# A change to a kernel

A Trainium2 kernel in raw Bass. Each change is traced through the code before it is run; then its result is given, and at the end why.

## The inputs

From the reference program:

~~~python
D_MODEL = 1024
BATCH = 1
SEQ = 512
DEPTH = 2
HEAD_DIM = 64
FOX_HEADS = (3 * D_MODEL) // (8 * HEAD_DIM)
FOX_WIDTH = FOX_HEADS * HEAD_DIM
DIFF_QK_DIM = 32
DIFF_V_DIM = 2 * DIFF_QK_DIM
DIFF_HEADS = D_MODEL // (4 * DIFF_V_DIM)
DIFF_WIDTH = DIFF_HEADS * DIFF_V_DIM
SGU_HEAD_DIM = 64
SGU_WIDTH = D_MODEL - FOX_WIDTH - DIFF_WIDTH
SGU_HEADS = SGU_WIDTH // SGU_HEAD_DIM
CHUNK = 128
Q_BLOCK = 128
IN_COLS = 3 * FOX_WIDTH + FOX_HEADS + 3 * DIFF_WIDTH + 2 * SGU_WIDTH
D_FF = 2816
ALPHA = (2 * DEPTH) ** 0.25
BETA = (8 * DEPTH) ** -0.25
LN_EPS = 1e-5
NEG_INF = -1e30
kernel_name = 'hybrid_fox_diff_sgu_macaron_deepnorm'
_drawn_inputs = setup_inputs
def setup_inputs(seed: int = 0) -> dict:
    key = jax.random.key(seed)
    ks = jax.random.split(key, 32)
    L, D, F = DEPTH, D_MODEL, D_FF
    def nrm(k, shape, scale):
        return jax.random.normal(k, shape, jnp.float32) * scale
    def gain(k, shape):
        return 1.0 + nrm(k, shape, 0.02)
    return {
        'x': nrm(ks[0], (BATCH, SEQ, D), 1.0),
        'ffn_a_w_gate': nrm(ks[1], (L, D, F), D ** -0.5),
        'ffn_a_w_up': nrm(ks[2], (L, D, F), D ** -0.5),
        'ffn_a_w_down': nrm(ks[3], (L, F, D), BETA * F ** -0.5),
        'norm_a_g': gain(ks[4], (L, D)),
        'norm_a_b': nrm(ks[5], (L, D), 0.02),
        'w_in': nrm(ks[6], (L, D, IN_COLS), D ** -0.5),
        'fox_f_bias': jax.random.uniform(ks[7], (L, FOX_HEADS), jnp.float32, 1.0, 4.0),
        'diff_lambda_q1': nrm(ks[8], (L, DIFF_QK_DIM), 0.1),
        'diff_lambda_k1': nrm(ks[9], (L, DIFF_QK_DIM), 0.1),
        'diff_lambda_q2': nrm(ks[10], (L, DIFF_QK_DIM), 0.1),
        'diff_lambda_k2': nrm(ks[11], (L, DIFF_QK_DIM), 0.1),
        'diff_norm_g': gain(ks[12], (L, DIFF_WIDTH)),
        'sgu_norm_g': gain(ks[13], (L, SGU_WIDTH)),
        'sgu_norm_b': nrm(ks[14], (L, SGU_WIDTH), 0.02),
        'sgu_w_s': nrm(ks[15], (L, SGU_HEADS, CHUNK, CHUNK), CHUNK ** -0.5),
        'sgu_b_s': 1.0 + nrm(ks[16], (L, SGU_HEADS, CHUNK), 0.1),
        'w_out': nrm(ks[17], (L, D, D), BETA * D ** -0.5),
        'norm_m_g': gain(ks[18], (L, D)),
        'norm_m_b': nrm(ks[19], (L, D), 0.02),
        'ffn_b_w_gate': nrm(ks[20], (L, D, F), D ** -0.5),
        'ffn_b_w_up': nrm(ks[21], (L, D, F), D ** -0.5),
        'ffn_b_w_down': nrm(ks[22], (L, F, D), BETA * F ** -0.5),
        'norm_b_g': gain(ks[23], (L, D)),
        'norm_b_b': nrm(ks[24], (L, D), 0.02),
    }
def setup_inputs(seed=0):
    import zlib
    import numpy as np
    out = dict(_drawn_inputs(seed))
    spreads = {}
    factors = {'diff_lambda_q1': 2.923,
     'diff_lambda_k1': 7.174,
     'diff_lambda_q2': 3.924,
     'diff_lambda_k2': 3.282,
     'diff_norm_g': 22.378,
     'sgu_norm_g': 32.903,
     'sgu_norm_b': 33.629,
     'sgu_b_s': 2.892}
    for name, (base, spread) in spreads.items():
        noise = np.random.default_rng([zlib.crc32(name.encode()), seed]).standard_normal(out[name].shape)
        drawn = base * np.exp(spread * noise) if base else spread * noise
        out[name] = __import__('jax').numpy.asarray(drawn.astype(out[name].dtype))
    for name, factor in factors.items():
        out[name] = (out[name] * factor).astype(out[name].dtype)
    return out
~~~

## The kernel

This version passes the check below. Parts that the changes do not touch are left out, as marked.

~~~python
from contextlib import ExitStack
import math
import numpy as np
import concourse.bass as bass
from concourse import mybir
ALU = mybir.AluOpType
ACT = mybir.ActivationFunctionType
F32 = mybir.dt.float32
F32R = mybir.dt.float32r
BF16 = mybir.dt.bfloat16
AX = mybir.AxisListType
P = 128
L = 2
D = 1024
S = 512
F = 2816
NT = S // P
NC = D // P
NPAIR = F // P // 2
HD = 64
FOX_H, DIFF_H, SGU_H = 6, 4, 6
FOX_W, DIFF_W, SGU_W = FOX_H * HD, DIFF_H * HD, SGU_H * HD
FOX_P, DIFF_P = FOX_H // 2, DIFF_H // 2
ALPHA = (2 * L) ** 0.25
EPS = 1e-5
NEG = -1e30
SLOPES = [2.0 ** (-8.0 * (h + 1) / DIFF_H) for h in range(DIFF_H)]
LAM_INIT = [0.8 - 0.6 * math.exp(-0.3 * l) for l in range(L)]
C_FQ, C_FK, C_FV, C_FF = 0, FOX_W, 2 * FOX_W, 3 * FOX_W
C_DQ = C_FF + FOX_H
C_DK, C_DV, C_Z = C_DQ + DIFF_W, C_DQ + 2 * DIFF_W, C_DQ + 3 * DIFF_W
NAT_COLS = [C_Z, C_Z + 256, C_Z + 512, C_FV, C_FV + 256, C_DV]
NPROJ = len(NAT_COLS) // 2
F_AT = C_FF - NAT_COLS[4]
SLOT = 2 * D
BODIES = FOX_P + DIFF_P
A_FFN, A_NAT, A_QK, A_WO, A_FFN2, A_ALL = (int(x) for x in np.cumsum([0, NPAIR, NPROJ, BODIES, 1, NPAIR]))
B_FFN, B_NAT, B_WO, B_FFN2, B_ALL = (int(x) for x in np.cumsum([0, NPAIR, NPROJ, 2, NPAIR]))
D_FFN, D_WO, D_FFN2, D_ALL = (int(x) for x in np.cumsum([0, NPAIR, 1, NPAIR]))
AU_FFN2, AU_ALL = A_WO, A_ALL - 1
BU_FFN2, BU_ALL = B_WO, B_ALL - 2
Y_WO, Y_FFN2, Y_ALL = NPAIR, NPAIR + 1, 2 * NPAIR + 1
STEPS = 2 * NT
FILL = (3, 3)
EARLY = [(0, "B", 0), (1, "B", D), (2, "A", 0), (5, "A", D), (6, "D", 0), (7, "D", D)]
LATE = [3, 4]
AMONG = 5
HALF = S // 2
HALF_BANKS = [(2, 3, 4, 5), (6, 7, 4, 5)]
def build(nc, x_in, a_w, b_w, d_w, gb_row, gb_col, mix_row, mix_col, ws_in, lamv, out):
    ctx = ExitStack()
    with ctx:
        def sb(name, shape, dt=F32):
            return ctx.enter_context(nc.sbuf_tensor(name, shape, dt))
        def sem(name):
            return ctx.enter_context(nc.semaphore(name))
        bank = [ctx.enter_context(nc.psum_tensor(f"bank{i}", [P, 512], F32)) for i in range(8)]
# ... lines 58 to 62 left out
        res = sb("res", [P, NT, D])
# ... lines 64 to 81 left out
        half = sb("half", [P, 4 * DIFF_H])
        brow = sb("brow", [P, S], F32R)
        sel = sb("sel", [P, 2, P], F32R)
        st = sb("st", [P, NT, 2, 6])
        mv = sb("mv", [P, NT, 2])
# ... lines 87 to 118 left out
        lo_ok = {s: sem(f"lo_ok_{s}") for s in "ABD"}
        used = {s: sem(f"used_{s}") for s in "AB"}
# ... lines 121 to 138 left out
        silu_ok = {s: sem(f"silu_ok_{s}") for s in "AB"}
        h32_ok = {s: sem(f"h32_ok_{s}") for s in "AB"}
        hhi_ok = {s: sem(f"hhi_ok_{s}") for s in "AB"}
        h_ok = {s: sem(f"h_ok_{s}") for s in "AB"}
        y_done = sem("y_done")
        y_free = sem("y_free")
        st_ok = sem("st_ok")
        mv_ok = sem("mv_ok")
# ... lines 147 to 151 left out
        nat_free = {s: sem(f"nat_free_{s}") for s in "AB"}
# ... lines 153 to 182 left out
        yt_ok = sem("yt_ok")
        wo_done = sem("wo_done")
        wo_free = sem("wo_free")
# ... lines 186 to 223 left out
        hhi = {"A": hl[:, 0, :], "B": hl[:, 2, :]}
        hlo = {"A": hl[:, 1, :], "B": hl[:, 3, :]}
# ... lines 226 to 232 left out
        Y_DIFF, Y_SGU = FOX_W, FOX_W + DIFF_W
# ... lines 234 to 237 left out
            def fill(s, n):
                if isinstance(n, int) and n == 0:
                    sp.dma_start(raw[s][:, :], w_in_dram[s][0, :, :]).then_inc(landed[s], 16)
                    return
                sp.wait_ge(lo_ok[s], n)
                sp.dma_start(raw[s][:, :], w_in_dram[s][bass.ds(n, 1), :, :].rearrange("a p n -> (a p) n")).then_inc(landed[s], 16)
            def norm_columns(q):
                sp.dma_start(gbc[:, :, :], gb_col[bass.ds(q, 1), :, :, :].rearrange("a p g c -> (a p) g c")).then_inc(gbc_landed, 16)
            def norm_rows(q):
                sp.dma_start(gbr[:, :, :], gb_row[bass.ds(q, 1), :, :].broadcast_to([P, 2, D])).then_inc(gbr_landed, 16)
            def norm_params(q):
                norm_columns(q)
                norm_rows(q)
            def ffn(l, f):
                a0 = l * A_ALL + (A_FFN2 if f else A_FFN)
                b0 = l * B_ALL + (B_FFN2 if f else B_FFN)
                with sp.Fori(0, NPAIR - 1) as i:
                    fill("A", a0 + i + 1)
                    fill("B", b0 + i + 1)
                    fill("D", l * D_ALL + f * D_FFN2 + i + 1)
                fill("A", a0 + NPAIR)
                q = 3 * l + 2 * f
                sp.wait_ge(x32_ok, (q + 1) * 2 * NC)
                sp.wait_ge(res_ok, q + 1)
                norm_params(q + 1)
# ... lines 263 to 301 left out
        def _(pool):
            g = nc.gpsimd
            n = 0
            def done(ins):
                nonlocal n
                n += 1
                ins.then_inc(const_ok, 1)
# ... lines 309 to 348 left out
            def wait_here():
                g.tensor_tensor(idle[:, 1:2], eps[:, :], eps[:, :], ALU.add)
            def scale_gain(q):
                pool.wait_ge(gbr_landed, 16 * q + 16)
                for w in range(2):
                    g.tensor_tensor(gbr[:, w, :], gbr[:, w, :], alpha[:, :].broadcast_to([P, D]), ALU.mult).then_inc(rs_step, 1)
            def residual(l, j):
# ... lines 356 to 360 left out
                for t in range(NT):
                    g.tensor_tensor(res[:, t, :], nat[:, t, :], gbr[:, 0, :], ALU.mult).then_inc(rs_step, 1)
                for t in range(NT):
                    pool.wait_ge(rs_step, s0 + 3 + t)
# ... lines 365 to 367 left out
            def root(v, out_, in_, step, k, ready, n_):
                g.tensor_tensor(v, in_, eps[:, :].broadcast_to([P, n_]), ALU.add).then_inc(step, 1)
                pool.wait_ge(step, k)
                g.tensor_tensor(out_, v, half[:, 0:n_], ALU.pow).then_inc(ready, 1)
            def norm(l, j):
                q = 3 * l + j
                for h in range(NT):
                    t = slice(h, h + 1)
                    pool.wait_ge(mv_ok, NT * q + h + 1)
                    root(ve[:, t], rstd[:, t], mv[:, t, 1], ve_ok, NT * q + h + 1, rstd_ok, 1)
                    pool.wait_ge(rstd_ok, NT * q + h + 5)
                    g.tensor_tensor(nmr0[:, t], mv[:, t, 0], rstd[:, t], ALU.mult).then_inc(nmr_step, 1)
                    pool.wait_ge(nmr_step, NT * q + h + 1)
                    g.tensor_tensor(nmr[:, t], nmr0[:, t], mone[:, :], ALU.mult).then_inc(nmr_ok, 1)
            pool.wait_ge(x_landed, 16)
            wait_here()
            with pool.Fori(0, L) as l:
# ... lines 385 to 399 left out
                        g.tensor_tensor(wlo["A"][:, c], raw["A"][:, c], whi["A"][:, c].bitcast(F32),
                                        ALU.subtract).then_inc(done_, 1)
# ... lines 402 to 407 left out
                g.tensor_tensor(wlo["A"][:, :], raw["A"][:, :], whi["A"][:, :].bitcast(F32),
                                ALU.subtract).then_inc(lo_ok["A"], 1)
                norm(l, 1)
                residual(l, 2)
# ... lines 412 to 415 left out
            pool.wait_ge(fin_pool, 1)
            g.tensor_tensor(nat[:, 0, :], nat[:, 0, :], gbr[:, 1, :], ALU.add).then_inc(fin_pool, 1)
        @block.scalar
        def _(act):
            a = nc.scalar
            def split(s, n):
                act.wait_ge(landed[s], n * 16 + 16)
                a.activation(whi[s][:, :], raw[s][:, :], ACT.Copy).then_inc(hi_ok[s], 1)
            def split_half(n, h, step):
                if h == 0:
                    act.wait_ge(landed["A"], n * 16 + 16)
                t = slice(h * D, h * D + D)
                a.activation(whi["A"][:, t], raw["A"][:, t], ACT.Copy).then_inc(step, 1)
            def turn_z(q, b_fill):
                act.wait_ge(gbc_landed, 16 * q + 16)
                for h in range(2):
                    for c in range(NC):
                        act.wait_ge(turned, q * NC + h * NT + c // 2 + 1)
                        if h == 1:
                            act.wait_ge(x_ok, q * 2 * NC + c + 1)
                        b = bank[HALF_BANKS[h][c // 2]]
                        a.activation(x32[c], b[:, (c % 2) * HALF:(c % 2) * HALF + HALF], ACT.Identity, bias=gbc[:, 1, c:c + 1],
                                     scale=gbc[:, 0, c:c + 1]).then_inc(x32_ok, 1)
                    if h == 0:
                        act.wait_ge(x2_landed, 16)
                        normalise(q, (2,))
                        split("B", b_fill)
            def normalise(q, tiles):
                for t in tiles:
                    act.wait_ge(nmr_ok, NT * q + t + 1)
                    a.activation(nat[:, t, :], res[:, t, :], ACT.Identity, bias=nmr[:, t:t + 1],
                                 scale=rstd[:, t:t + 1]).then_inc(za_ok, 1)
            def ffn(l, f):
                turn_z(3 * l + 2 * f, l * B_ALL + f * B_FFN2)
                def pair(i, last):
                    it = l * 2 * NPAIR + f * NPAIR + i
                    y = l * Y_ALL + f * Y_FFN2 + i
                    act.wait_ge(y_done, y * 8)
                    split("D", l * D_ALL + f * D_FFN2 + i)
                    act.wait_ge(used["A"], l * AU_ALL + f * AU_FFN2 + i + 1)
                    a.activation(silu["A"], bank[0][:, :], ACT.Silu).then_inc(silu_ok["A"], 1)
                    split("A", l * A_ALL + f * A_FFN2 + i + 1)
                    act.wait_ge(h32_ok["A"], it + 1)
                    a.activation(hhi["A"], h32["A"], ACT.Copy).then_inc(hhi_ok["A"], 1)
                    act.wait_ge(used["B"], l * BU_ALL + f * BU_FFN2 + i + 1)
                    for h in range(2):
                        a.activation(silu["B"][:, h * 256:h * 256 + 256], bank[2][:, h * 256:h * 256 + 256],
                                     ACT.Silu).then_inc(silu_ok["B"], 1)
                    for h in range(2):
                        act.wait_ge(h32_ok["B"], it * 2 + h + 1)
                        a.activation(hhi["B"][:, h * 256:h * 256 + 256], h32["B"][:, h * 256:h * 256 + 256],
                                     ACT.Copy).then_inc(hhi_ok["B"], 1)
                    if not last:
                        split("B", l * B_ALL + f * B_FFN2 + i + 1)
                with act.Fori(0, NPAIR - 1) as i:
                    pair(i, False)
                pair(NPAIR - 1, True)
                normalise(3 * l + 2 * f + 1, (0, 1))
            act.wait_ge(lam_step, 2)
            a.activation(lame[:, :, :], lams[:, :, :], ACT.Exp).then_inc(lame_ok, 1)
            act.wait_ge(pos_ok, 2)
            split("A", 0)
            with act.Fori(0, L) as l:
                ffn(l, 0)
                turn_z(3 * l + 1, l * B_ALL + B_NAT)
                for j in range(NPROJ):
                    for s in "AB":
                        k = 2 * j + (s == "B")
                        if s == "A":
                            act.wait_ge(used["A"], l * AU_ALL + A_NAT + j + 1)
                        else:
                            act.wait_ge(used["B"], l * BU_ALL + B_NAT + j + 1)
                        if s == "A":
                            split(s, l * A_ALL + A_NAT + j + 1)
# ... lines 490 to 520 left out
                split("B", l * B_ALL + B_WO)
                act.wait_ge(y_done, (l * Y_ALL + Y_WO) * 8)
                split("D", l * D_ALL + D_WO)
                def query(body, b):
                    act.wait_ge(q_done, body + 1)
                    a.activation(qhi, bank[6][:, :], ACT.Copy, scale=qscale[:, bass.ds(b, 1)]).then_inc(qhi_ok, 1)
                def key(b):
                    act.wait_ge(used["A"], l * AU_ALL + A_QK + b + 1)
                    a.activation(khi, bank[7][:, :], ACT.Copy).then_inc(khi_ok, 1)
                def heads(b, d, carry, last):
                    body = l * BODIES + b
                    K = body * STEPS
                    maps = 1 if d is None else 2
                    KD = None if d is None else (l * DIFF_P + d) * STEPS
                    def exp(k):
                        for m in range(maps):
                            act.wait_ge(max_ok[m], (K if m == 0 else KD) + k + 1)
                            if k >= 2 or carry:
                                act.wait_ge(pt_done, K + k - 1)
                            w = (k % NT + 1) * P
                            i = 2 * (k % 2) + m
                            a.activation(s32[:, i, 0:w], bank[i][:, 0:w], ACT.Exp, bias=negm[:, i:i + 1],
                                         accum_out=rsum[:, i:i + 1]).then_inc(exp_ok[m], 1)
                    def p_hi(k):
                        w = (k % NT + 1) * P
                        act.wait_ge(pt_done, K + k + 1)
                        if k >= 2 or carry:
                            act.wait_ge(pv_done, K + k - 1)
                        a.activation(pthi[k % 2][:, 0:w], bank[4 + k % 2][:, 0:w], ACT.Copy).then_inc(pthi_ok, 1)
# ... lines 550 to 575 left out
                def y_hi(i):
                    act.wait_ge(yt_done, l * NC + i + 1)
                    c = ([e[0] for e in EARLY] + LATE)[i]
                    b = 6 + i % 2 if i < len(EARLY) else i - len(EARLY)
                    a.activation(xhi[:, c, :], bank[b][:, :], ACT.Copy).then_inc(ythi_ok, 1)
# ... lines 581 to 597 left out
        def _(pe):
            t_ = nc.tensor
            def product(out_, pairs, start=True, stop=True, check=False):
                n = 3 * len(pairs)
                k = 0
                for (shi, slo), (mhi, mlo) in pairs:
                    for a_, b_ in ((shi, mhi), (shi, mlo), (slo, mhi)):
                        k += 1
                        ins = t_.matmul(out_, a_, b_, start=(start and k == 1), stop=(stop and k == n), skip_group_check=check)
                return ins
            def w(s, lo, n):
                return whi[s][:, lo:lo + n], wlo[s][:, lo:lo + n]
            def x(c, lo=0, n=S):
                return xhi[:, c, lo:lo + n], xlo[:, c, lo:lo + n]
            def turn_z(q, h, y):
                for t in range(2):
                    if h == 0:
                        pe.wait_ge(za_ok, 3 * q + t + 1)
                    elif t == 0:
                        pe.wait_ge(za_ok, 3 * q + 3)
                    else:
                        pe.wait_ge(zd_ok, q + 1)
                    for i in range(NT):
                        b = HALF_BANKS[h][i]
                        if t == 0 and (b >= 6 or h == 0 and b >= 4):
                            pe.wait_ge(y_free, y * 8 + b - 3)
                        elif t == 0 and h == 1:
                            pe.wait_ge(x32_ok, q * 2 * NC + 2 * i + 2)
                        for c in (2 * i, 2 * i + 1):
                            lo = (c % 2) * HALF + t * P
                            ins = t_.transpose(bank[b][:, lo:lo + P], nat[:, 2 * h + t, c * P:c * P + P], ident[:, :])
                        if t == 1:
                            ins.then_inc(turned, 1)
            def first(q, y, n, chunk):
                for h in range(2):
                    if h == 0:
                        turn_z(q, 0, y)
                        pe.wait_ge(lo_ok["A"], n + 1)
                    for c in range(NC):
                        if h == 0 and c == NC - 2:
                            turn_z(q, 1, y)
                        pe.wait_ge(x_ok, q * 2 * NC + h * NC + c + 1)
                        ins = chunk(h, c)
                ins.then_inc(used["A"], 1)
            def outputs(y, parts, bank_free=None):
                def part(o, n):
                    stat, slot, off, _ = parts[n]
                    t, hf = divmod(o, 2)
                    if n == 0:
                        pe.wait_ge(y_free, y * 8 + o + 1)
                        if bank_free and o < 4:
                            bank_free(4 + o)
                    ins = product(bank[4 + o % 4][:, :], [(stat(t), w(slot, off + hf * 512, 512))],
                                  start=(n == 0), stop=(n == 1))
                    if n == 1:
                        ins.then_inc(y_done, 1)
                for n in range(2):
                    parts[n][3](0)
                    for o in range(4):
                        part(o, n)
                for n in range(2):
                    parts[n][3](1)
                for o in range(4, 8):
                    part(o, 0)
                    part(o, 1)
            def ffn(l, f):
                def gate_up(s, i, halved=False):
                    n = l * A_ALL + f * A_FFN2 + i if s == "A" else l * B_ALL + f * B_FFN2 + i
                    it = l * 2 * NPAIR + f * NPAIR + i
                    b = 0 if s == "A" else 2
                    def chunk(h, c):
                        lo, n_ = (0, S) if h is None else (h * HALF, HALF)
                        for g in range(2):
                            ins = product(bank[b + g][:, lo:lo + n_], [(w(s, (g * NC + c) * P, P), x(c, lo, n_))],
                                          start=(c == 0), stop=(c == NC - 1))
                        return ins
                    pe.wait_ge(h32_ok[s], it if s == "A" else it * 2)
                    if halved:
                        first(3 * l + 2 * f, l * Y_ALL + f * Y_FFN2, n, chunk)
                    else:
                        pe.wait_ge(lo_ok[s], n + 1)
                        for c in range(NC):
                            ins = chunk(None, c)
                        ins.then_inc(used[s], 1)
                def down(i):
                    it = l * 2 * NPAIR + f * NPAIR + i
                    pe.wait_ge(lo_ok["D"], l * D_ALL + f * D_FFN2 + i + 1)
                    waits = {"A": lambda r: pe.wait_ge(h_ok["A"], it + 1) if r == 0 else None,
                             "B": lambda r: pe.wait_ge(h_ok["B"], it * 2 + r + 1)}
                    outputs(l * Y_ALL + f * Y_FFN2 + i,
                            [(lambda t, s=s: (hhi[s][:, t * P:t * P + P], hlo[s][:, t * P:t * P + P]), "D", k * D, waits[s])
                             for k, s in enumerate("AB")])
                gate_up("A", 0, True)
                with pe.Fori(0, NPAIR - 1) as i:
                    gate_up("B", i)
                    down(i)
                    gate_up("A", i + 1)
                gate_up("B", NPAIR - 1)
                down(NPAIR - 1)
            def project(l, b):
                n = l * A_ALL + A_QK + b
                for g in range(2):
                    if g == 0 and not (isinstance(b, int) and b == 0):
                        pe.wait_ge(qw_ok, l * BODIES + b)
                    else:
                        pe.wait_ge(lo_ok["A"], n + 1)
                    k = 0
                    for c in range(NC):
                        (shi, slo), (mhi, mlo) = w("A", (g * NC + c) * P, P), x(c)
                        for a_, b_ in ((shi, mhi), (shi, mlo), (slo, mhi)):
                            k += 1
                            ins = t_.matmul(bank[6 + g][:, :], a_, b_, start=(k == 1), stop=(k == 3 * NC))
                            if k == 3 * NC:
                                ins.then_inc(*((used["A"], 1) if g else (q_done, 1)))
                            yield
            def turn_y(l, i):
                early = i < len(EARLY)
                c = EARLY[i][0] if early else LATE[i - len(EARLY)]
                if early and i >= 2:
                    pe.wait_ge(yt_ok, l * NC + i - 1)
                b = 6 + i % 2 if early else i - len(EARLY)
                for t in range(NT):
                    ins = t_.transpose(bank[b][:, t * P:t * P + P], nat[:, t, c * P:c * P + P], ident[:, :])
                ins.then_inc(yt_done, 1)
            def early_output(l, u, parts):
                t, hf = divmod(u, 2)
                for n in parts:
                    c, s, off = EARLY[n]
                    if n == 0 and u >= 2:
                        pe.wait_ge(wo_free, l * 8 + u - 1)
                    ins = product(bank[6 + u % 2][:, :], [(x(c, t * P, P), w(s, off + hf * 512, 512))],
                                  start=(n == 0), stop=(n == len(EARLY) - 1))
                if n == len(EARLY) - 1:
                    ins.then_inc(wo_done, 1)
            def early(l):
                for i in range(len(EARLY)):
                    turn_y(l, i)
                    yield
                pe.wait_ge(yt_ok, l * NC + len(EARLY))
                pe.wait_ge(lo_ok["A"], l * A_ALL + A_WO + 1)
                pe.wait_ge(lo_ok["B"], l * B_ALL + B_WO + 1)
                pe.wait_ge(lo_ok["D"], l * D_ALL + D_WO + 1)
                for u in range(AMONG):
                    for h in range(2):
                        early_output(l, u, range(3 * h, 3 * h + 3))
                        yield
            def heads(l, b, d, carry, last):
                body = l * BODIES + b
                K = body * STEPS
                maps = 1 if d is None else 2
                KD = None if d is None else (l * DIFF_P + d) * STEPS
                rows = HD // maps
                def scores(k):
                    hh, t = divmod(k, NT)
                    n_ = (t + 1) * P
                    for m in range(maps):
                        i = 2 * (k % 2) + m
                        if k >= 2 or (carry and (m == 0 or d > 0)):
                            pe.wait_ge(exp_ok[m], (K if m == 0 else KD) + k - 1)
                        r = hh * HD + m * rows
                        product(bank[i][:, 0:n_], [((qhi[r:r + rows, t * P:t * P + P], qlo[r:r + rows, t * P:t * P + P]),
                                                    (khi[r:r + rows, 0:n_], klo[r:r + rows, 0:n_]))], stop=False)
                        t_.matmul(bank[i][:, 0:n_], sel[0:65, hh, :], brow[0:65, 0:n_], start=False, stop=False)
                        t_.matmul(bank[i][:, t * P:n_], identb[:, :], maskb[:, :], start=False, stop=True).then_inc(s_done[m], 1)
# ... lines 762 to 774 left out
                def values(k):
                    hh, t = divmod(k % STEPS, NT)
                    pe.wait_ge(pt_ok, K + k + 1)
                    vc = (b - 1 if k < 0 else b) * 2 * HD + hh * HD
                    both = bank[4 + k % 2][:, 0:2 * HD].rearrange("p (a n) -> p a n", a=2)
                    for e in range(t + 1):
                        t_.matmul(both, pthi[k % 2][:, e * P:e * P + P], vals[:, e, :, bass.ds(vc, HD)],
                                  start=(e == 0), stop=(e == t), skip_group_check=True)
                        ins = t_.matmul(both[:, 0, :], ptlo[k % 2][:, e * P:e * P + P], vhi[:, e, bass.ds(vc, HD)],
                                        start=False, stop=(e == t), skip_group_check=True)
                    ins.then_inc(pv_done, 1)
                between = early(l) if last else project(l, b + 1)
                def fill(i):
                    for _ in range(1 if last else FILL[i]):
                        next(between, None)
# ... lines 790 to 824 left out
            with pe.Fori(0, L) as l:
                ffn(l, 0)
                def natural(s, j, halved=False):
                    def chunk(h, c):
                        for t in range(NT) if h is None else (2 * h, 2 * h + 1):
                            ins = product(bank[t + (4 if s == "B" else 0)][:, 0:256], [(x(c, t * P, P), w(s, c * 256, 256))],
                                          start=(c == 0), stop=(c == NC - 1))
                        return ins
                    n = (l * A_ALL + A_NAT if s == "A" else l * B_ALL + B_NAT) + j
                    pe.wait_ge(nat_free[s], l * NT * NPROJ + j * NT)
                    if halved:
                        first(3 * l + 1, l * Y_ALL + NPAIR, n, chunk)
                    else:
                        pe.wait_ge(lo_ok[s], n + 1)
                        for c in range(NC):
                            ins = chunk(None, c)
                        ins.then_inc(used[s], 1)
                natural("A", 0, True)
# ... lines 843 to 875 left out
                pe.wait_ge(y_ok, l + 1)
                for i in range(len(LATE)):
                    turn_y(l, len(EARLY) + i)
                early_output(l, 7, range(2, len(EARLY)))
                pe.wait_ge(lo_ok["B"], l * B_ALL + B_WO + 2)
                pe.wait_ge(o_ok, (l + 1) * BODIES * STEPS)
                outputs(l * Y_ALL + Y_WO,
                        [(lambda t, c=c: x(c, t * P, P), "B", k * D,
                          lambda r, k=k: pe.wait_ge(yt_ok, l * NC + len(EARLY) + k + 1) if r == 0 else None)
                         for k, c in enumerate(LATE)],
                        lambda b: pe.wait_ge(wo_free, l * 8 + b + 1) if b >= 6 else None)
                ffn(l, 1)
        @block.vector
        def _(dve):
            v = nc.vector
            def f32(ap):
                return ap.bitcast(F32)
            def split(s, n):
                dve.wait_ge(hi_ok[s], n + 1)
                v.tensor_tensor(wlo[s][:, :], raw[s][:, :], f32(whi[s][:, :]), ALU.subtract).then_inc(lo_ok[s], 1)
            def half_chunk(q, h, c):
                n = q * 2 * NC + h * NC + c
                t = slice(h * HALF, h * HALF + HALF)
                if c < NC:
                    dve.wait_ge(x32_ok, n + 1)
                    v.tensor_copy(xhi[:, c, t], x32[c]).then_inc(xhi_ok, 1)
                if c >= 1:
                    dve.wait_ge(xhi_ok, n)
                    v.tensor_tensor(xlo[:, c - 1, t], x32[c - 1], f32(xhi[:, c - 1, t]), ALU.subtract).then_inc(x_ok, 1)
            def turn(q, b_fill, begun):
                for h in range(2):
                    for c in range(begun if h == 0 else 0, NC + 1):
                        half_chunk(q, h, c)
                        if h == 0 and c == (5 if begun else 4):
                            dve.wait_ge(rstd_ok, NT * q + NT)
                            dve.wait_ge(x2_landed, 16)
                            last = NT - 1
                            v.tensor_scalar(nat[:, last, :], res[:, last, :], mv[:, last, 0:1], rstd[:, last:last + 1],
                                            ALU.subtract, ALU.mult).then_inc(zd_ok, 1)
                    if h == 0:
                        split("B", b_fill)
            def accumulate(o, b, scale, step):
                t, hf = divmod(o, 2)
                r = res[:, t, hf * 512:hf * 512 + 512]
                v.scalar_tensor_tensor(out=r, in0=bank[b][:, :], scalar=scale, in1=r,
                                       op0=ALU.mult, op1=ALU.add).then_inc(step, 1)
            def add(y, o, scale):
                dve.wait_ge(y_done, y * 8 + o + 1)
                accumulate(o, 4 + o % 4, scale, y_free)
            def add_outputs(y, scale):
                dve.wait_ge(y_free, y * 8 + 4)
                for o in range(8):
                    add(y, o, scale)
            def last_outputs(l, j, y, scale):
                q = 3 * l + j
                dve.wait_ge(y_free, y * 8 + 4)
                for half in range(2):
                    for i in range(5):
                        if i < 4:
                            add(y, 4 * half + i, scale)
                        if i >= 1:
                            o = 4 * half + i - 1
                            if half == 1 and i >= 3 and j < 2:
                                for c in (0, 1, 2) if i == 3 else (3,):
                                    half_chunk(q + 1, 0, c)
                            t, hf = divmod(o, 2)
                            dve.wait_ge(y_free, y * 8 + 4 + o + 1)
                            v.bn_stats(st[:, t, hf, :], res[:, t, hf * 512:hf * 512 + 512]).then_inc(st_ok, 1)
                            if hf == 1:
                                dve.wait_ge(st_ok, q * 8 + o + 1)
                                wait_here(6 + t)
                                v.bn_aggr(mv[:, t, :], st[:, t, :, :].rearrange("p a n -> p (a n)")).then_inc(mv_ok, 1)
            def ffn(l, f):
                turn(3 * l + 2 * f, l * B_ALL + f * B_FFN2, 4 * f)
                def pair(i):
                    it = l * 2 * NPAIR + f * NPAIR + i
                    split("D", l * D_ALL + f * D_FFN2 + i)
                    dve.wait_ge(silu_ok["A"], it + 1)
                    dve.wait_ge(hhi_ok["A"], it)
                    v.tensor_tensor(h32["A"], silu["A"], bank[1][:, :], ALU.mult).then_inc(h32_ok["A"], 1)
                    split("A", l * A_ALL + f * A_FFN2 + i + 1)
                    dve.wait_ge(hhi_ok["A"], it + 1)
                    v.tensor_tensor(hlo["A"], h32["A"], f32(hhi["A"]), ALU.subtract).then_inc(h_ok["A"], 1)
                    for h in range(2):
                        t = slice(h * 256, h * 256 + 256)
                        dve.wait_ge(silu_ok["B"], it * 2 + h + 1)
                        v.tensor_tensor(h32["B"][:, t], silu["B"][:, t], bank[3][:, t], ALU.mult).then_inc(h32_ok["B"], 1)
                    for h in range(2):
                        t = slice(h * 256, h * 256 + 256)
                        dve.wait_ge(hhi_ok["B"], it * 2 + h + 1)
                        v.tensor_tensor(hlo["B"][:, t], h32["B"][:, t], f32(hhi["B"][:, t]), ALU.subtract).then_inc(h_ok["B"], 1)
                with dve.Fori(0, NPAIR - 1) as i:
                    pair(i)
                    dve.wait_ge(res_ok, 3 * l + 2 * f + 1)
                    add_outputs(l * Y_ALL + f * Y_FFN2 + i, 0.5)
                    split("B", l * B_ALL + f * B_FFN2 + i + 1)
                pair(NPAIR - 1)
                last_outputs(l, 2 * f, l * Y_ALL + f * Y_FFN2 + NPAIR - 1, 0.5)
            def wait_here(i):
                v.memset(idle[0:1, i:i + 1], 0.0)
            for b in range(4):
                v.memset(free[0:1, b:b + 1], 0.0).then_inc(y_free, 1)
            for b in range(2):
                v.memset(free[0:1, 4 + b:5 + b], 0.0).then_inc(za_ok, 1)
            dve.wait_ge(lam_landed, 16)
            v.tensor_tensor(lamp[:, :, :, 0, :], lamp[:, :, :, 0, :], lamp[:, :, :, 1, :], ALU.mult).then_inc(lam_step, 1)
            dve.wait_ge(lam_step, 1)
            v.tensor_reduce(lams[:, :, :], lamp[:, :, :, 0, :], AX.X, ALU.add).then_inc(lam_step, 1)
            dve.wait_ge(lame_ok, 1)
            v.tensor_tensor(nlam[:, :], lame[:, :, 1], lame[:, :, 0], ALU.subtract).then_inc(lam_step, 1)
# ... lines 986 to 992 left out
            with dve.Fori(0, L) as l:
# ... lines 994 to 996 left out
                v.tensor_copy(nlam1[:, :], nlam[:, bass.ds(l, 1)]).then_inc(nlam1_ok, 1)
                v.tensor_scalar(diff_g, diff_g, olam[:, bass.ds(l, 1)], None, ALU.mult).then_inc(dgs_ok, 1)
                split("A", l * A_ALL + A_NAT + 1)
                split("B", l * B_ALL + B_NAT + 1)
# ... lines 1001 to 1003 left out
                for t in range(NT):
                    v.bn_stats(gst[:, t, :], nat[:, t, 0:SGU_W]).then_inc(gst_ok, 1)
                dve.wait_ge(gst_ok, l * NT + NT)
                wait_here(4)
                for t in range(NT):
                    v.bn_aggr(gmv[:, t, :], gst[:, t, :]).then_inc(gmv_ok, 1)
                dve.wait_ge(wshi_ok, l + 1)
                v.tensor_tensor(wslo, wsr, f32(wshi), ALU.subtract).then_inc(wslo_ok, 1)
                def values(k):
                    s = "AB"[k % 2]
                    lo, n = ((0, 256), (256, FOX_W - 256), (FOX_W, DIFF_W))[k - 3]
                    for t in range(NT):
                        src = bank[t + (4 if s == "B" else 0)]
                        dve.wait_ge(vhi_ok, l * 3 * NT + (k - 3) * NT + t + 1)
                        if k == 4:
                            v.tensor_tensor(flog[:, t, :], src[:, F_AT:F_AT + FOX_H], f_bias, ALU.add).then_inc(f_ok, 1)
                        v.tensor_tensor(vlo[:, t, lo:lo + n], src[:, 0:n], f32(vhi[:, t, lo:lo + n]),
                                        ALU.subtract).then_inc(nat_free[s], 1)
# ... lines 1022 to 1030 left out
                for t in range(NT):
                    dve.wait_ge(gg_ok, l * NT + t + 1)
                    v.tensor_tensor(nat[:, t, 0:SGU_W], nat[:, t, 0:SGU_W], sgu_b, ALU.add).then_inc(gb_ok, 1)
                values(4)
                dve.wait_ge(f_ok, l * NT + NT)
# ... lines 1036 to 1056 left out
                def query(body, b):
                    v.tensor_copy(sel[0:65, :, :], selall[0:65, bass.ds(b * 2, 2)].broadcast_to([65, 2, P])).then_inc(qk_ok, 1)
                    dve.wait_ge(qhi_ok, body + 1)
                    v.scalar_tensor_tensor(out=qlo, in0=bank[6][:, :], scalar=qscale[:, bass.ds(b, 1)], in1=f32(qhi),
                                           op0=ALU.mult, op1=ALU.subtract).then_inc(qk_ok, 1)
                def key(body):
                    dve.wait_ge(khi_ok, body + 1)
                    v.tensor_tensor(klo, bank[7][:, :], f32(khi), ALU.subtract).then_inc(qk_ok, 1)
                def y_lo(i):
                    dve.wait_ge(ythi_ok, l * NC + i + 1)
                    c = ([e[0] for e in EARLY] + LATE)[i]
                    b = 6 + i % 2 if i < len(EARLY) else i - len(EARLY)
                    v.tensor_tensor(xlo[:, c, :], bank[b][:, :], f32(xhi[:, c, :]), ALU.subtract).then_inc(yt_ok, 1)
                def early_add(u):
                    if u == 0:
                        dve.wait_ge(res_ok, 3 * l + 2)
                    dve.wait_ge(wo_done, l * 8 + u + 1)
                    accumulate(u, 6 + u % 2, 1.0, wo_free)
# ... lines 1075 to 1099 left out
                def heads(b, d, carry, last):
                    body = l * BODIES + b
                    K = body * STEPS
                    maps = 1 if d is None else 2
                    KD = None if d is None else (l * DIFF_P + d) * STEPS
                    def row_max(k):
                        w_ = (k % NT + 1) * P
                        for m in range(maps):
                            i = 2 * (k % 2) + m
                            dve.wait_ge(s_done[m], (K if m == 0 else KD) + k + 1)
                            v.tensor_reduce(negm[:, i:i + 1], bank[i][:, 0:w_], AX.X, ALU.max,
                                            negate=True).then_inc(max_ok[m], 1)
                    def inverse(k):
                        dve.wait_ge(exp_ok[0], K + k + 1)
                        i = 2 * (k % 2)
                        j = k % STEPS
                        v.reciprocal(rinv[:, j, 0:1], rsum[:, i:i + 1]).then_inc(rinv_ok, 1)
                    def mix(k):
                        i = 2 * (k % 2)
                        dve.wait_ge(exp_ok[0], K + k + 1)
                        dve.wait_ge(exp_ok[1], KD + k + 1)
                        v.reciprocal(rinv[:, k, :], rsum[:, i:i + 2]).then_inc(rinv_ok, 1)
                        dve.wait_ge(rinv_ok, K + k + 1)
                        v.scalar_tensor_tensor(out=wlam[:, k:k + 1], in0=rinv[:, k, 1:2], scalar=rsum[:, i:i + 1],
                                               in1=nlam1[:, :], op0=ALU.mult, op1=ALU.mult).then_inc(wlam_ok, 1)
                        dve.wait_ge(wlam_ok, KD + k + 1)
                        w_ = (k % NT + 1) * P
                        v.scalar_tensor_tensor(out=s32[:, i, 0:w_], in0=s32[:, i + 1, 0:w_], scalar=wlam[:, k:k + 1],
                                               in1=s32[:, i, 0:w_], op0=ALU.mult, op1=ALU.add).then_inc(mixp_ok, 1)
                    def p_lo(k):
                        w_ = (k % NT + 1) * P
                        dve.wait_ge(pthi_ok, K + k + 1)
                        v.tensor_tensor(ptlo[k % 2][:, 0:w_], bank[4 + k % 2][:, 0:w_], f32(pthi[k % 2][:, 0:w_]),
                                        ALU.subtract).then_inc(pt_ok, 1)
                    def output(k):
                        j = k % STEPS
                        hh, t = divmod(j, NT)
                        dve.wait_ge(pv_done, K + k + 1)
                        o = nat[:, t, bass.ds((b - 1 if k < 0 else b) * 2 * HD + hh * HD, HD)]
                        dve.wait_ge(rinv_ok, K + k + 1)
                        b_ = bank[4 + k % 2]
                        v.tensor_scalar(olo[:, k % 2, :], b_[:, HD:2 * HD], rinv[:, j, 0:1], None, ALU.mult).then_inc(olo_ok, 1)
                        dve.wait_ge(olo_ok, K + k + 1)
                        v.scalar_tensor_tensor(out=o, in0=b_[:, 0:HD], scalar=rinv[:, j, 0:1], in1=olo[:, k % 2, :],
                                               op0=ALU.mult, op1=ALU.add).then_inc(o_ok, 1)
# ... lines 1145 to 1214 left out
CONSTS = 10 + 2 * L + BODIES + 1 + 2 + 2 + DIFF_H
def lay_out(i):
    def cols(w, n, width):
        return w.reshape(NC, P, n, width).transpose(2, 1, 0, 3)
    def ffn(l, k):
        g, u = (cols(i[f"ffn_{k}_w_{x}"][l], 2 * NPAIR, P) for x in ("gate", "up"))
        gu = np.stack([g, u], 2).reshape(NPAIR, 2, P, SLOT)
        d = i[f"ffn_{k}_w_down"][l].reshape(NPAIR, 2, P, D).transpose(0, 2, 1, 3).reshape(NPAIR, P, SLOT)
        return gu[:, 0], gu[:, 1], d
    A, B, Dn = [], [], []
# ... lines 1225 to 1228 left out
        def qk(q, k, n):
            return np.stack([cols(w[:, q:q + n * P], n, P), cols(w[:, k:k + n * P], n, P)], 2).reshape(n, P, SLOT)
        def wo(c, e):
            return i["w_out"][l].reshape(NC, P, D)[[c, e]].transpose(1, 0, 2).reshape(1, P, SLOT)
# ... lines 1233 to 1237 left out
    A, B, Dn = np.concatenate(A + [A[0][0:1]]), np.concatenate(B), np.concatenate(Dn)
# ... lines 1239 to 1253 left out
def kernel(**inputs):
# ... lines 1255 to 1258 left out
    for name, a in lay_out({k: np.asarray(v) for k, v in inputs.items()}).items():
        a = np.ascontiguousarray(a)
        arrays[f"in_{name}"] = a
        args.append(nc.dram_tensor(f"in_{name}", a.shape, mybir.dt.from_np(a.dtype), kind="ExternalInput").ap())
    args.append(nc.dram_tensor("out", (P, NT, D), F32, kind="ExternalOutput").ap())
# ... lines 1264 to 1268 left out
~~~

## The check

Each version is built for the chip and then run in the instruction-level simulator with its race detector on. The run must end, and the outputs must be finite and agree with the reference within bounds. A version can fail by a data race, a semaphore race, a deadlock, NaN or inf, wrong values, a read of memory that it has not written, or a refusal by the build. The simulator fills memory that was never written with NaN and refuses most reads of bytes that still belong to an earlier tile.

## Change 1, to the kernel above

~~~diff
--- before.py
+++ after.py
@@ -46,6 +46,7 @@
 LATE = [3, 4]
 AMONG = 5
 HALF = S // 2
+HELD = 1
 HALF_BANKS = [(2, 3, 4, 5), (6, 7, 4, 5)]
 def build(nc, x_in, a_w, b_w, d_w, gb_row, gb_col, mix_row, mix_col, ws_in, lamv, out):
     ctx = ExitStack()
@@ -628,10 +629,11 @@
                             ins = t_.transpose(bank[b][:, lo:lo + P], nat[:, 2 * h + t, c * P:c * P + P], ident[:, :])
                         if t == 1:
                             ins.then_inc(turned, 1)
-            def first(q, y, n, chunk):
+            def first(q, y, n, chunk, held):
                 for h in range(2):
                     if h == 0:
                         turn_z(q, 0, y)
+                        held()
                         pe.wait_ge(lo_ok["A"], n + 1)
                     for c in range(NC):
                         if h == 0 and c == NC - 2:
@@ -639,7 +641,7 @@
                         pe.wait_ge(x_ok, q * 2 * NC + h * NC + c + 1)
                         ins = chunk(h, c)
                 ins.then_inc(used["A"], 1)
-            def outputs(y, parts, bank_free=None):
+            def outputs(y, parts, only, bank_free=None):
                 def part(o, n):
                     stat, slot, off, _ = parts[n]
                     t, hf = divmod(o, 2)
@@ -651,15 +653,30 @@
                                   start=(n == 0), stop=(n == 1))
                     if n == 1:
                         ins.then_inc(y_done, 1)
-                for n in range(2):
-                    parts[n][3](0)
-                    for o in range(4):
-                        part(o, n)
-                for n in range(2):
-                    parts[n][3](1)
-                for o in range(4, 8):
+                if only[0] == 0:
+                    for n in range(2):
+                        parts[n][3](0)
+                        for o in range(4):
+                            part(o, n)
+                    for n in range(2):
+                        parts[n][3](1)
+                for o in only[only[0] == 0 and 4:]:
                     part(o, 0)
                     part(o, 1)
+            def down(l, f, i, only=range(8)):
+                it = l * 2 * NPAIR + f * NPAIR + i
+                pe.wait_ge(lo_ok["D"], l * D_ALL + f * D_FFN2 + i + 1)
+                waits = {"A": lambda r: pe.wait_ge(h_ok["A"], it + 1) if r == 0 else None,
+                         "B": lambda r: pe.wait_ge(h_ok["B"], it * 2 + r + 1)}
+                outputs(l * Y_ALL + f * Y_FFN2 + i,
+                        [(lambda t, s=s: (hhi[s][:, t * P:t * P + P], hlo[s][:, t * P:t * P + P]), "D", k * D, waits[s])
+                         for k, s in enumerate("AB")], only)
+            def project_out(l, only):
+                outputs(l * Y_ALL + Y_WO,
+                        [(lambda t, c=c: x(c, t * P, P), "B", k * D,
+                          lambda r, k=k: pe.wait_ge(yt_ok, l * NC + len(EARLY) + k + 1) if r == 0 else None)
+                         for k, c in enumerate(LATE)], only,
+                        lambda b: pe.wait_ge(wo_free, l * 8 + b + 1) if b >= 6 else None)
             def ffn(l, f):
                 def gate_up(s, i, halved=False):
                     n = l * A_ALL + f * A_FFN2 + i if s == "A" else l * B_ALL + f * B_FFN2 + i
@@ -673,27 +690,20 @@
                         return ins
                     pe.wait_ge(h32_ok[s], it if s == "A" else it * 2)
                     if halved:
-                        first(3 * l + 2 * f, l * Y_ALL + f * Y_FFN2, n, chunk)
+                        first(3 * l + 2 * f, l * Y_ALL + f * Y_FFN2, n, chunk,
+                              lambda: project_out(l, range(8 - HELD, 8)) if f else None)
                     else:
                         pe.wait_ge(lo_ok[s], n + 1)
                         for c in range(NC):
                             ins = chunk(None, c)
                         ins.then_inc(used[s], 1)
-                def down(i):
-                    it = l * 2 * NPAIR + f * NPAIR + i
-                    pe.wait_ge(lo_ok["D"], l * D_ALL + f * D_FFN2 + i + 1)
-                    waits = {"A": lambda r: pe.wait_ge(h_ok["A"], it + 1) if r == 0 else None,
-                             "B": lambda r: pe.wait_ge(h_ok["B"], it * 2 + r + 1)}
-                    outputs(l * Y_ALL + f * Y_FFN2 + i,
-                            [(lambda t, s=s: (hhi[s][:, t * P:t * P + P], hlo[s][:, t * P:t * P + P]), "D", k * D, waits[s])
-                             for k, s in enumerate("AB")])
                 gate_up("A", 0, True)
                 with pe.Fori(0, NPAIR - 1) as i:
                     gate_up("B", i)
-                    down(i)
+                    down(l, f, i)
                     gate_up("A", i + 1)
                 gate_up("B", NPAIR - 1)
-                down(NPAIR - 1)
+                down(l, f, NPAIR - 1, range(8) if f else range(8 - HELD))
             def project(l, b):
                 n = l * A_ALL + A_QK + b
                 for g in range(2):
@@ -833,7 +843,8 @@
                     n = (l * A_ALL + A_NAT if s == "A" else l * B_ALL + B_NAT) + j
                     pe.wait_ge(nat_free[s], l * NT * NPROJ + j * NT)
                     if halved:
-                        first(3 * l + 1, l * Y_ALL + NPAIR, n, chunk)
+                        first(3 * l + 1, l * Y_ALL + NPAIR, n, chunk,
+                              lambda: down(l, 0, NPAIR - 1, range(8 - HELD, 8)))
                     else:
                         pe.wait_ge(lo_ok[s], n + 1)
                         for c in range(NC):
@@ -879,11 +890,7 @@
                 early_output(l, 7, range(2, len(EARLY)))
                 pe.wait_ge(lo_ok["B"], l * B_ALL + B_WO + 2)
                 pe.wait_ge(o_ok, (l + 1) * BODIES * STEPS)
-                outputs(l * Y_ALL + Y_WO,
-                        [(lambda t, c=c: x(c, t * P, P), "B", k * D,
-                          lambda r, k=k: pe.wait_ge(yt_ok, l * NC + len(EARLY) + k + 1) if r == 0 else None)
-                         for k, c in enumerate(LATE)],
-                        lambda b: pe.wait_ge(wo_free, l * 8 + b + 1) if b >= 6 else None)
+                project_out(l, range(8 - HELD))
                 ffn(l, 1)
         @block.vector
         def _(dve):
@@ -929,22 +936,37 @@
             def last_outputs(l, j, y, scale):
                 q = 3 * l + j
                 dve.wait_ge(y_free, y * 8 + 4)
-                for half in range(2):
-                    for i in range(5):
-                        if i < 4:
-                            add(y, 4 * half + i, scale)
-                        if i >= 1:
-                            o = 4 * half + i - 1
-                            if half == 1 and i >= 3 and j < 2:
-                                for c in (0, 1, 2) if i == 3 else (3,):
-                                    half_chunk(q + 1, 0, c)
-                            t, hf = divmod(o, 2)
-                            dve.wait_ge(y_free, y * 8 + 4 + o + 1)
-                            v.bn_stats(st[:, t, hf, :], res[:, t, hf * 512:hf * 512 + 512]).then_inc(st_ok, 1)
-                            if hf == 1:
-                                dve.wait_ge(st_ok, q * 8 + o + 1)
-                                wait_here(6 + t)
-                                v.bn_aggr(mv[:, t, :], st[:, t, :, :].rearrange("p a n -> p (a n)")).then_inc(mv_ok, 1)
+                def stats(o):
+                    t, hf = divmod(o, 2)
+                    dve.wait_ge(y_free, y * 8 + 4 + o + 1)
+                    v.bn_stats(st[:, t, hf, :], res[:, t, hf * 512:hf * 512 + 512]).then_inc(st_ok, 1)
+                    if hf == 1:
+                        dve.wait_ge(st_ok, q * 8 + o + 1)
+                        wait_here(6 + t)
+                        v.bn_aggr(mv[:, t, :], st[:, t, :, :].rearrange("p a n -> p (a n)")).then_inc(mv_ok, 1)
+                for o in range(4):
+                    add(y, o, scale)
+                    if o >= 1:
+                        stats(o - 1)
+                stats(3)
+                late = 8 - HELD if j < 2 else 8
+                for o in range(4, late):
+                    add(y, o, scale)
+                    if o >= 5:
+                        stats(o - 1)
+                if j < 2:
+                    stats(late - 1)
+                    half_chunk(q + 1, 0, 0)
+                    half_chunk(q + 1, 0, 1)
+                    for o in range(late, 8):
+                        add(y, o, scale)
+                        half_chunk(q + 1, 0, 2 + o - late)
+                    for c in range(2 + HELD, 4):
+                        half_chunk(q + 1, 0, c)
+                    for o in range(late, 8):
+                        stats(o)
+                else:
+                    stats(7)
             def ffn(l, f):
                 turn(3 * l + 2 * f, l * B_ALL + f * B_FFN2, 4 * f)
                 def pair(i):
~~~

### Trace

1. The diff in order.
- `HELD = 1` is a new constant.
- `first(..., held)` calls `held()` on the PE after `turn_z(q, 0, y)` and before the wait on `lo_ok["A"]`.
- `outputs(y, parts, only, ...)` issues a subset of the eight outputs into banks 4..7, with `y_free` and `y_done`.
- `down` and `project_out` become helpers. They read `hhi`/`hlo` with slot D, and `xhi`/`xlo` chunks 3 and 4 with slot B.
- `ffn` issues outputs 0..6 of the last down when f is 0, and all eight when f is 1.
- `natural("A", 0, True)` issues down's output 7. `gate_up("A", 0, True)` with f = 1 issues project_out's output 7.
- `last_outputs` on DVE reorders `add`, `stats` and `half_chunk`.
- The ACT, Pool and SP programs are untouched.

2. Does the `only` slicing pick the right outputs? For `range(8)`, `only[0] == 0 and 4` is 4, so the tail is 4..7. For `range(7)` the tail is 4, 5, 6. For `range(7, 8)` the slice is `only[False:]`, whose index is 0, so the tail is 7. The two calls together cover 0..7 once. The held call skips `parts[n][3]`, but the first call on the same engine has already made those waits for r = 0 and r = 1.

3. Bank and count for output 7. `part(7, 0)` waits for `y_free >= y*8 + 8`. Four initial increments plus 8 per earlier unit make this the adds of outputs 0..3, so output 3 has left bank 7. `turn_z(q, 0, y)` with the following y waits `y*8 + 1` for bank 4 and `y*8 + 2` for bank 5, which are the adds of outputs 4 and 5. Both were issued earlier. `turn_z(q, 1, y)` waits `y*8 + 4` for bank 7, the add of output 7, and the held product precedes it on the PE. Banks stay separate.

4. Can DVE and PE wait on each other? With j = 0, DVE does adds 0..3 with stats 0..3, adds 4, 5, 6 with stats 4, 5, then `stats(6)` and `half_chunk(q + 1, 0, 0)`. That last needs `x32_ok`, hence `turned`, hence PE's half-0 transposes. Those need `za_ok` for tiles 0 and 1, whose statistics are outputs 0..3. The PE then issues output 7 without needing any `x_ok`. DVE's `half_chunk(..., 1)` and `add(7)` follow. `stats(7)` feeds tile 3, which is needed only in half 1. No cycle appears.

5. Are the half-chunks still in order? The order is c = 0, 1, then add(7), c = 2, then `range(3, 4)`, c = 3. That is four, matching `begun = 4*f` for f = 1. With j = 2, `late` is 8: adds 4..7 with stats 4..6, then `stats(7)`. Increments of `st_ok`, `mv_ok`, `y_free` and `x_ok` keep their totals.

6. Held down, slot D. It reads `whi["D"]` and `wlo["D"]`. The next ACT write is `split("D", l * D_ALL + D_WO)` behind `act.wait_ge(y_done, (l * Y_ALL + Y_WO) * 8)`. Y_WO is NPAIR = 11, so in layer 0 that is 88, which includes output 7. DVE's write follows `hi_ok`. Slot D is covered.

7. Held down, `hhi`/`hlo`. ACT now writes `x32[0..7]` of the next turn on `turned`, possibly during the held matmuls. Where `x32` lives is in left-out lines, so any overlap with `hl` cannot be judged.

8. Held project_out, moving to q = 2 in layer 0. Its stationary operands are `x(c, 384, 128)` for c = 3 and 4. DVE's early `half_chunk` writes columns `0:256` of chunks 0..3. Columns 384..511 are written only in half 1, behind transposes issued after the held product. These bytes do not overlap.

9. Held project_out, slot B. The moving operand is `w("B", k*D + 512, 512)`, that is `whi["B"]` columns 512..1023 and 1536..2047, plus `wlo["B"]`. Who writes `whi["B"]` next? ACT's `ffn(l, 1)` starts with `turn_z(2, B_FFN2)`, and at the end of h = 0 it runs `normalise(q, (2,))` and `split("B", b_fill)`, which writes all of `whi["B"][:, :]`. Does anything order that write after the held matmuls?
 - `act.wait_ge(turned, q * NC + h * NT + c // 2 + 1)`: for q = 2, h = 0, c = 7 this is 16 + 4 = 20. The PE increments it on the last half-0 transpose, before `held()`. With all eight outputs ahead of `turn_z`, this count implied the B reads were over. The held output is now behind it.
 - `x2_landed >= 16` concerns an input load.
 - `nmr_ok >= NT*q + 3` comes from tile 2's statistics, outputs 4 and 5, which DVE handles before add(7).
 - `landed["B"] >= n*16 + 16`: the printed `fill` waits only `lo_ok["B"] >= n`, a DVE count of the Wo slot's split, which precedes the product.
 - The `x_ok` wait applies only to `h == 1`, and no `y_done` or `used["B"]` wait stands in `turn_z`.
 The path is open.

10. Does the same hold for `wlo["B"]`? DVE writes it in `turn`, after its own `add(7)`, which waited on `y_done` for output 7. That half is ordered. `whi["B"]` alone is exposed, since ACT never looks at DVE's add on this path.

11. Is there another ordering through SP? Part of the SP program is left out. If the fill for B_FFN2 sat behind something that needed output 7, the write would be ordered; the printed waits show nothing of the kind. The engines run independent streams joined only by semaphores, as the Trainium skill's architecture page says, so being shorter on the PE gives no ordering. The held product is 6 matmuls, while ACT still has its last x32 chunks and a 1024-column normalise to do, so values may well come out right. The two accesses nevertheless stay unordered.

12. For q = 1, ACT's `split("B", B_NAT)` hits a slot whose last reader is `gate_up("B", NPAIR - 1)`, issued before the transposes. It is safe there. The fault belongs to the mixer's output projection, in each layer.

13. Weighing. Counts, banks, slices and progress hold. The fault met is ACT overwriting `whi["B"]` for the second FFN while PE's held output 7 of project_out may still read the Wo weights. `turned` used to close it and no longer does. The `x32` placement is a second, unseen risk of the same kind. The forecast is a data race reported by the detector; the remaining hope for a pass is an unseen SP wait.

Verdict before the run: it fails with a data race (chance of passing: 10 in 100).

### Result

The version failed with a data race.

~~~text
RaceCondition: Single-core race (core 0)
WRITE(whiB) without proper synchronization with prior op READ(whiB) which is PE instruction #3353, but this WRITE is only synchronized with PE instructions through #3350.
Prior Instruction I-4560 :  PE Matmult out=[dt.float32@bank7_set:[[512, 128], [1, 512]]] in=[dt.float32r@whiB_set+512:[[2048, 128], [1, 512]], dt.float32r@xlo_set+1920:[[4096, 128], [1, 128]]] start_tensor_calc=False stop_tensor_calc=False tile_size=(128, 128) tile_position=(0, 0) 
Current Instruction I-1827 : ACT Activation wait:S[landed_B]>=R[Activation_tmp_1824] out=[dt.float32r@whiB_set:[[2048, 128], [1, 2048]]] in=[dt.float32@rawB_set:[[2048, 128], [1, 2048]], 0, 1, 0] func=ActivationFunctionType.Copy  update:S[hi_ok_B]++1
~~~

## Trying a fix

Step 9 found it. The READ is the third matmul, chunk 3 against whiB+512, of the held `project_out` output 7 (PE #3353); the WRITE is ACT's `split("B", b_fill)`, ordered only through #3350 by `turned`. ACT must wait for that output's `y_done`.

~~~diff
--- before.py
+++ after.py
@@ -428,5 +428,5 @@
                 t = slice(h * D, h * D + D)
                 a.activation(whi["A"][:, t], raw["A"][:, t], ACT.Copy).then_inc(step, 1)
-            def turn_z(q, b_fill):
+            def turn_z(q, b_fill, y=None):
                 act.wait_ge(gbc_landed, 16 * q + 16)
                 for h in range(2):
@@ -441,4 +441,6 @@
                         act.wait_ge(x2_landed, 16)
                         normalise(q, (2,))
+                        if y is not None:
+                            act.wait_ge(y_done, y * 8)
                         split("B", b_fill)
             def normalise(q, tiles):
@@ -448,5 +450,5 @@
                                  scale=rstd[:, t:t + 1]).then_inc(za_ok, 1)
             def ffn(l, f):
-                turn_z(3 * l + 2 * f, l * B_ALL + f * B_FFN2)
+                turn_z(3 * l + 2 * f, l * B_ALL + f * B_FFN2, l * Y_ALL + f * Y_FFN2)
                 def pair(i, last):
                     it = l * 2 * NPAIR + f * NPAIR + i
~~~

For f = 1 in layer 0 the wait asks for 96, which only output 7 of `project_out` completes, so every read of `whiB` is over. The PE reaches that product with half-0 transposes and adds 0..3 alone, neither behind this ACT wait, so no cycle forms. Later `y_done` increments follow on the same PE. The `x32` placement of step 7 stays unseen, but the run passed the held down without a report. A second hidden fault is the remaining risk. Chance of passing: 88 in 100.

The patched version passed the check.

The run confirms that the wait orders the write, and the check finds no second fault; the patched version was not run on a chip. It cures the fault. Given up is overlap of the split of slot B with output 7. The `y` for f = 0 asks only for outputs that the PE issued earlier. The forecast's "adds 0..3 alone" is false: the half-0 transposes also wait for adds 4 and 5, still none behind this wait.

## Why change 1 failed

The deciding rule is in the Trainium skill's architecture page: engines are ordered only through semaphores. An increment on a matmul or transpose covers the reads that the PE issued before it, and none that it issues after. Before the change all eight outputs stood ahead of the transposes that raise `turned`, so ACT's wait covered them. On a chip the FFN weights could replace the Wo weights under the matmul. Timing may hide this; the version was not run on a chip.

The trace in hindsight. Step 9 decided it, by walking the ACT waits before `split("B", b_fill)`. It passed over one, `act.wait_ge(gbc_landed, 16 * q + 16)` at the head of `turn_z`; the message shows that this wait does not order the write either. Rechecked and holding: `turned` 20, `y_free` y·8 + 8 for bank 7, 88 for `Y_WO`, six matmuls in the held product.

Steps 7 and 11 left doubts on left-out lines. The message settles step 11: no SP wait orders the write. The patched version still writes `x32` in half 0 with no wait for the held output, before its new `y_done` wait for q = 2 and with no such wait for q = 1, so the overlap feared in step 7 raises no race in the simulator.

Step 12's view that q = 1 is safe for slot B follows from PE order, since `gate_up("B", NPAIR - 1)` is issued before the transposes; the patched version adds no wait there and passes.

To carry over. When matmuls are moved behind a semaphore increment on the PE, list every buffer they read and check that each engine that next overwrites one waits, directly or through other engines, for something raised by the last of those matmuls or by a later matmul, transpose or drain on the PE. Here `y_done` protected slot D, DVE's own add protected `wlo["B"]`, and nothing protected `whi["B"]`.
